# A change to a kernel

A Trainium2 kernel in raw Bass for eight cores. Each change is traced through the code before it is run; then its result is given, and at the end why.

## The inputs

From the reference program:

~~~python
D_MODEL = 1024
BATCH = 8
SEQ = 2048
DEPTH = 1
MLA_HEADS = 8
MLA_NOPE = 64
MLA_ROPE = 32
MLA_V = 64
Q_LORA = 384
KV_LORA = 256
ROPE_THETA = 10000.0
SWA_HEADS = 8
SWA_KV_HEADS = 2
SWA_HEAD_DIM = 64
WINDOW = 128
Q_BLOCK = 128
D_FF = 4 * D_MODEL
EPS = 1e-6
MIX_WIDTH = MLA_HEADS * MLA_V + SWA_HEADS * SWA_HEAD_DIM
SWA_Q_COLS = SWA_HEADS * SWA_HEAD_DIM
SWA_KV_COLS = SWA_KV_HEADS * SWA_HEAD_DIM
IN_COLS = Q_LORA + KV_LORA + MLA_ROPE + SWA_Q_COLS + 2 * SWA_KV_COLS
N_MOD = 6
kernel_name = "hybrid_mla_swa_sink_alibi_sqrelu_adaln"
def setup_inputs(seed: int = 0) -> dict:
    key = jax.random.key(seed)
    ks = jax.random.split(key, 20)
    n = jax.random.normal
    f32 = jnp.float32
    return {
        "x": n(ks[0], (BATCH, SEQ, D_MODEL), f32),
        "c": n(ks[1], (BATCH, D_MODEL), f32),
        "w_ada": n(ks[2], (DEPTH, D_MODEL, N_MOD * D_MODEL), f32) * D_MODEL ** -0.5,
        "b_ada": n(ks[3], (DEPTH, N_MOD * D_MODEL), f32) * 0.02,
        "norm_mix_g": 1.0 + 0.05 * n(ks[4], (DEPTH, D_MODEL), f32),
        "w_in": n(ks[5], (DEPTH, D_MODEL, IN_COLS), f32) * D_MODEL ** -0.5,
        "g_qa": 1.0 + 0.05 * n(ks[6], (DEPTH, Q_LORA), f32),
        "w_qb": n(ks[7], (DEPTH, Q_LORA, MLA_HEADS, MLA_NOPE + MLA_ROPE), f32) * Q_LORA ** -0.5,
        "g_kva": 1.0 + 0.05 * n(ks[8], (DEPTH, KV_LORA), f32),
        "w_kvb": n(ks[9], (DEPTH, KV_LORA, MLA_HEADS, MLA_NOPE + MLA_V), f32) * KV_LORA ** -0.5,
        "sinks": 0.5 * n(ks[10], (DEPTH, SWA_HEADS), f32),
        "w_o": n(ks[11], (DEPTH, MIX_WIDTH, D_MODEL), f32) * MIX_WIDTH ** -0.5,
        "norm_mlp_g": 1.0 + 0.05 * n(ks[12], (DEPTH, D_MODEL), f32),
        "w_up": n(ks[13], (DEPTH, D_MODEL, D_FF), f32) * D_MODEL ** -0.5,
        "w_down": n(ks[14], (DEPTH, D_FF, D_MODEL), f32) * D_FF ** -0.5,
        "final_g": 1.0 + 0.05 * n(ks[15], (D_MODEL,), f32),
    }
~~~

## The kernel

This version passes the check below. Parts that the changes do not touch are left out, as marked.

~~~python
import numpy as np
import concourse.bass as bass
import concourse.mybir as mybir
from concourse.bass_utils import run_bass_kernel_spmd
from contextlib import ExitStack
F32 = mybir.dt.float32
BF16 = mybir.dt.bfloat16
ALU = mybir.AluOpType
AF = mybir.ActivationFunctionType
T = 2048
D = 1024
NT = 16
KC = 8
NG = 4
EPS = 1e-6
NEG = -1.0e6
PH_ALL = "sa012x3yce"
def _sz(dt):
    return 2 if dt == BF16 else 4
class Alloc:
    def __init__(self, name, lo, hi, phases):
        self.name, self.lo, self.hi, self.phases = name, lo, hi, phases
        self.bufs = []
        self.overl = []
class Buf:
    __slots__ = ("name", "alloc", "w", "r", "dsem", "dcnt")
    def __init__(self, name, alloc=None):
        self.name, self.alloc = name, alloc
        self.w = None
        self.r = []
        self.dsem = None
        self.dcnt = 0
        if alloc is not None:
            alloc.bufs.append(self)
class Op:
    __slots__ = ("eng", "fn", "deps", "sig", "cnt", "dma", "dbuf", "dval")
    def __init__(self, eng, fn):
        self.eng, self.fn = eng, fn
        self.deps = []
        self.sig = False
        self.cnt = 0
        self.dma = False
        self.dbuf = None
        self.dval = 0
class Sched:
    ENGS = ["pe", "act", "dve", "pool", "sp"]
    def __init__(self):
        self.ops = {e: [] for e in self.ENGS}
        self.final = []
    def _add_dep(self, op, d, kind):
        if d is None or d is op:
            return
        if (not d.dma) and d.eng == op.eng:
            if op.eng == "pe" or op.eng == "sp":
                return
        op.deps.append((d, d.dbuf.dcnt if d.dma else 0))
# ... lines 57 to 74 left out
    def op(self, eng, fn, r=(), w=()):
        o = Op(eng, fn)
        self._collect(o, r, w)
        self.ops[eng].append(o)
        return o
    def dma(self, q, fn, key, r=(), w=()):
        o = Op(q, fn)
        o.dma = True
        o.dbuf = key
        self._collect(o, r, w)
        key.dcnt += 16
        o.dval = key.dcnt
        self.ops[q].append(o)
        return o
    def emit(self, nc, es, block, handles):
        sem_budget = [0]
        def newsem(name):
            sem_budget[0] += 1
            return es.enter_context(nc.semaphore(name))
# ... lines 94 to 114 left out
        def run(e, h):
            seen = {}
            for o in self.ops[e]:
                need = {}
                for (d, dv) in o.deps:
                    if d.dma:
                        k, v = d.dbuf.dsem, dv
                    else:
                        k, v = esem[d.eng], d.cnt
                    kk = k.num
                    if seen.get(kk, 0) >= v:
                        continue
                    if kk not in need or need[kk][1] < v:
                        need[kk] = (k, v)
                for kk, (k, v) in need.items():
                    h.wait_ge(k, v)
                    seen[kk] = v
                ins = o.fn(h)
                if o.dma:
                    ins.then_inc(o.dbuf.dsem, 16)
                elif o.sig:
                    ins.then_inc(esem[e], 1)
            if e == "sp":
                fin = {}
                for o in self.final:
                    kk = o.dbuf.dsem.num
                    if kk not in fin or fin[kk][1] < o.dval:
                        fin[kk] = (o.dbuf.dsem, o.dval)
                for kk, (k, v) in fin.items():
                    h.wait_ge(k, v)
        @block.tensor
        def _(h):
            run("pe", h)
        @block.scalar
        def _(h):
            run("act", h)
        @block.vector
        def _(h):
            run("dve", h)
        @block.gpsimd
        def _(h):
            run("pool", h)
        @block.sync
        def _(h):
            run("sp", h)
class Arena:
    def __init__(self, nbytes, plan):
        self.nbytes, self.plan = nbytes, plan
        self.allocs = []
        self.t = None
    def alloc(self, name, nbytes, phases):
        nbytes = (nbytes + 63) // 64 * 64
        lo = self.plan[name] if self.plan is not None else 0
        a = Alloc(name, lo, lo + nbytes, phases)
        if self.plan is not None:
            for o in self.allocs:
                if o.lo < a.hi and a.lo < o.hi:
                    assert not set(o.phases) & set(a.phases), (o.name, a.name)
                    o.overl.append(a)
                    a.overl.append(o)
        self.allocs.append(a)
        return a
    def ap(self, a, shape, dtype, byte_off=0, p0=0):
# ... lines 178 to 184 left out
        if dtype != BF16:
            v = v.bitcast(dtype)
        if len(shape) == 3:
            v = v.rearrange("p (a b) -> p a b", a=shape[1], b=shape[2])
        elif len(shape) == 4:
            v = v.rearrange("p (a b c) -> p a b c", a=shape[1], b=shape[2], c=shape[3])
        return v
def place(asked, nbytes):
    rnd = np.random.RandomState(1)
    for attempt in range(6000):
        amp = 0.5 + 2.0 * (attempt % 4)
        keys = [(a.phases == PH_ALL, (a.hi - a.lo) * (len(a.phases) if attempt % 3 == 2 else 1) * (1.0 + amp * rnd.rand())) for a in asked]
        cut = rnd.randint(2, len(PH_ALL))
        done, plan = [], {}
        for i in sorted(range(len(asked)), key=lambda i: keys[i], reverse=True):
            a = asked[i]
            size = a.hi - a.lo
            busy = sorted((l, h) for l, h, ph in done if ph & set(a.phases))
            if attempt % 2 and PH_ALL.index(a.phases[0]) >= cut:
                lo = nbytes - size
                for l, h in sorted(busy, key=lambda b: -b[1]):
# ... lines 206 to 219 left out
            plan[a.name] = lo
        if len(plan) == len(asked):
            return plan
    raise RuntimeError("no placement found")
SBUF_BYTES = 207 * 1024
def build_program(plan=None):
    nc = bass.Bass("TRN2", target_bir_lowering=False)
    S = Sched()
    AR = Arena(SBUF_BYTES, plan)
    def din(name, shape, dt=F32):
        return nc.dram_tensor(name, list(shape), dt, kind="ExternalInput").ap()
    xt_d = din("xt", [NG * 128, KC * 512])
    cols_d = din("cols", [128, 96])
    wada_d = din("wada", [24 * 128, 2048])
# ... lines 234 to 244 left out
    out_d = nc.dram_tensor("out", [NG * 128, KC * 512], F32, kind="ExternalOutput").ap()
    es = ExitStack()
    with es:
        AR.t = es.enter_context(nc.sbuf_tensor("arena", [128, AR.nbytes // 2], BF16))
        PS = es.enter_context(nc.psum_tensor("ps", [128, 8, 512], F32))
        bankb = [Buf(f"bank{i}") for i in range(8)]
        def bk(i, rows=None, cols=None):
            r0, r1 = rows if rows else (0, 128)
            c0, c1 = cols if cols else (0, 512)
            return PS[r0:r1, i, c0:c1]
        def region(name, shape, dtype, phases):
            free = 1
            for s in shape[1:]:
                free *= s
            a = AR.alloc(name, free * _sz(dtype), phases)
            return a, AR.ap(a, shape, dtype)
        def tile1(name, shape, dtype, phases):
            a, v = region(name, shape, dtype, phases)
            return v, Buf(name, a)
        IDENTB, bIDENT = tile1("identb", [128, 128], BF16, PH_ALL)
        ONESB, bONES = tile1("onesb", [128, 128], BF16, PH_ALL)
        EPSC, bEPS = tile1("epsc", [128, 1], F32, PH_ALL)
        a_MOD, MODCOL = region("modcol", [128, 48], F32, PH_ALL)
        bMOD = [Buf(f"mod{j}", a_MOD) for j in range(24)]
        COLS, bCOLS = tile1("cols", [128, 96], F32, PH_ALL)
        CCOL, BADA, GQKV, SINK = COLS[:, 0:8], COLS[:, 8:56], COLS[:, 80:85], COLS[:, 88:96]
        GCOLS = COLS[:, 56:80].rearrange("p (a b) -> p a b", a=3, b=8)
        GC1, bGC1 = tile1("gc1", [128, 8], F32, PH_ALL)
        GC2, bGC2 = tile1("gc2", [128, 8], F32, PH_ALL)
        SILU, bSILU = tile1("silu", [128, 8], BF16, PH_ALL)
        SHC, bSHC = tile1("shc", [128, 8, 2], BF16, PH_ALL)
        SHL, bSHL = tile1("shl", [128, 8], F32, PH_ALL)
        BCOL, bBCOL = tile1("bcol", [128, 16], F32, PH_ALL)
        BTMP, bBTMP = tile1("btmp", [128, 16, 2], F32, PH_ALL)
        SK8, bSK8 = tile1("sk8", [128, 8], F32, PH_ALL)
        H2T, bH2 = [], []
        WUP, bWUP, WDN, bWDN = [], [], [], []
        def mlp_weights(pu, pd):
            i = len(WUP)
            v, b = tile1(f"WUP{i}", [128, 8, 1024], BF16, pu)
            WUP.append(v)
            bWUP.append(b)
            v, b = tile1(f"WDN{i}", [128, 8, 1024], BF16, pd)
            WDN.append(v)
            bWDN.append(b)
        mlp_weights("ce", "ce")
        for g in range(NG):
            a, v = region(f"H2T{g}", [128, 8, 512], BF16, "ce")
            H2T.append(v)
            bH2.append([Buf(f"H2T{g}_{k}", a) for k in range(8)])
        SQ2, bSQ2 = [], []
        NSQ2 = 12
        for i in range(NSQ2):
            v, b = tile1(f"SQ2{i}", [128, 512], BF16, "3yce")
            SQ2.append(v)
            bSQ2.append(b)
        ACC2, bACC2 = tile1("ACC2", [128, 512], F32, "e")
        RX2, bRX2 = tile1("RX2", [128, 512], F32, "ce")
        TMP, bTMP = [], []
        for i in range(2):
            v, b = tile1(f"TMP{i}", [128, 512], F32, "ce")
            TMP.append(v)
            bTMP.append(b)
        MIXT, bMIXT = [], []
        for g in range(NG):
            a, v = region(f"MIXT{g}", [128, 8, 512], BF16, "012x3yc"[(0, 1, 2, 4)[g]:])
            MIXT.append(v)
            bMIXT.append([Buf(f"MIXT{g}_{c}", a) for c in range(4)] + [[Buf(f"MIXT{g}_s{n}", a) for n in range(4)]])
        X1T, bX1, bX1D = [], [], []
        for g in range(NG):
            a, v = region(f"X1T{g}", [128, 8, 512], F32, ("3yce", "yce", "ce", "ce")[g])
            X1T.append(v)
            bX1.append([Buf(f"X1T{g}_{k}", a) for k in range(8)])
            bX1D.append(Buf(f"X1D{g}", a))
        WO, bWO = tile1("WO", [128, 8, D], BF16, "3yc")
        mlp_weights("e", "e")
        UT, bUT = [], []
        for i in range(2):
            a, v = region(f"UT{i}", [128, 8, 512], BF16, "e")
            UT.append(v)
            bUT.append([Buf(f"UT{i}_{f}", a) for f in range(8)])
        K_, bK, V_E0, bV, bVones = [], [], [], [], []
        for g in range(NG):
            ph = ("a012x3y", "012x3y", "12x3y", "x3y")[g]
            a, v = region(f"K{g}", [128, 8, 512], BF16, ph)
            K_.append(v)
            bK.append([[Buf(f"K{g}_{h}n", a), Buf(f"K{g}_{h}p", a)] for h in range(8)])
# ... lines 332 to 335 left out
        a_SWK, SWK = region("SWK", [128, T], BF16, "a012x3y")
        bSWK = [Buf(f"SWK{g}", a_SWK) for g in range(NG)]
        a_SWV = AR.alloc("SWV", 16 * 192 * 2, "sa012x3y")
        bSWV = [Buf(f"SWV{t}", a_SWV) for t in range(NT)]
# ... lines 340 to 359 left out
        NQ = 12
# ... lines 361 to 379 left out
        NSQ = 6
# ... lines 381 to 396 left out
        TK = [LATF[:, i, :] for i in range(2)]
# ... lines 398 to 418 left out
        PSTR = AR.nbytes // 2
        arena_handle = AR.t
        def rap(off, dims, parts=128):
            return bass.AP(tensor=arena_handle, offset=off, ap=[[PSTR, parts]] + [list(d) for d in dims])
        def v_tile_out(t):
            return rap(V_E0[t // 4] + (t % 4) * 768, [[192, 4], [128, 2], [1, 64]])
        def vaug(t, h):
            return rap(V_E0[t // 4] + (t % 4) * 768 + (h // 2) * 192 + (0 if h % 2 == 0 else 64), [[1, 128]])
        def swv_tile_out(t):
            return rap(SWV_E0 + t * 192, [[128, 2], [1, 64]])
        def swvaug(t, kv):
            return rap(SWV_E0 + t * 192 + (0 if kv == 0 else 64), [[1, 128]])
        def bcast_row(d_ap, n):
            return bass.AP(tensor=d_ap.tensor, offset=d_ap.offset, ap=[[0, 128], [1, n]])
        def mm(bank, rows, cols, lhsT, rhs, start, stop, r):
            S.op("pe", lambda h: h.matmul(bk(bank, rows, cols), lhsT=lhsT, rhs=rhs, start=start, stop=stop),
                 r=r, w=[bankb[bank]])
        def rstd_rows(bank, dst, bdst, nf):
            S.op("act", lambda h: h.activation(out=dst, in_=bk(bank), func=AF.Ln, scale=1.0 / nf, bias=EPSC),
                 r=[bankb[bank], bEPS], w=[bdst])
            S.op("act", lambda h: h.activation(out=dst, in_=dst, func=AF.Exp, scale=-0.5), r=[bdst], w=[bdst])
        def copy_on(eng, out, in_, r, w):
            if eng == "act":
                S.op("act", lambda h: h.activation(out=out, in_=in_, func=AF.Copy), r=r, w=w)
            else:
                S.op(eng, lambda h: h.tensor_copy(out=out, in_=in_), r=r, w=w)
        def ada_dma(n2, slot):
            S.dma("pool", lambda h: h.dma_start(out=WAD[slot].rearrange("p a b -> p (a b)"),
                                                in_=wada_d[n2 * 128:(n2 + 1) * 128, :]), bWAD[slot], w=[bWAD[slot]])
        def ada_items(n2, slot, bank, nxt=None):
            items = []
            for half in range(2):
                def go(half=half):
                    for k in range(8):
                        mm(bank, None, (half, half + 1), WAD[slot][:, k, half * 128:(half + 1) * 128], SILU[:, k:k + 1],
                           k == 0, k == 7, [bSILU, bWAD[slot]])
                    if half == 1:
                        S.op("dve", lambda h: h.tensor_tensor(out=MODCOL[:, 2 * n2:2 * n2 + 2], in0=bk(bank, None, (0, 2)),
                                                              in1=BADA[:, 2 * n2:2 * n2 + 2], op=ALU.add),
                             r=[bankb[bank], bCOLS], w=[bMOD[n2]])
                        if nxt is not None:
                            ada_dma(nxt, slot)
                items.append(go)
            return items
        sq_ctr = [0]
        def x_dma(G, after=()):
            for i in range(2):
                S.dma("sp", lambda h, i=i: h.dma_start(
                    out=XT[:, 4 * i:4 * i + 4, :].rearrange("p a b -> p (a b)"),
                    in_=xt_d[G * 128:(G + 1) * 128, i * 2048:(i + 1) * 2048]), bXD[i], r=list(after),
                      w=[bXD[i]] + bXT[4 * i:4 * i + 4])
        def x_square(k):
            S.op("act", lambda h: h.activation(out=SQX[k], in_=XT[:, k, :], func=AF.Square),
                 r=[bXD[k // 4], bXT[k]], w=[bSQX[k]])
        def x_sum(k, bank):
            mm(bank, None, None, ONESB, SQX[k], k == 0, k == 7, [bONES, bSQX[k]])
            if k == 7:
                rstd_rows(bank, RX, bRX, D)
        def x_scale(k):
            S.op("dve", lambda h: h.scalar_tensor_tensor(out=HT[:, k, :], in0=XT[:, k, :], scalar=GC1[:, k:k + 1],
                                                         in1=RX, op0=ALU.mult, op1=ALU.mult),
                 r=[bXD[k // 4], bXT[k], bRX, bGC1], w=[bHT[k]])
        class Rot:
            def __init__(self, banks):
                self.banks, self.i = banks, 0
            def next(self):
                b = self.banks[self.i % len(self.banks)]
                self.i += 1
                return b
        hold = [None]
        def group(rot, rows, cols, pairs, after):
            st = {}
            items = []
            n = len(pairs)
            for i, (l, rr_, bufs) in enumerate(pairs):
                def go(i=i, l=l, rr_=rr_, bufs=bufs):
                    if i == 0:
                        st["b"] = rot.next()
                    mm(st["b"], rows, cols, l, rr_, i == 0, i == n - 1, bufs)
                    if i == n - 1:
                        if hold[0] is None:
                            after(st["b"])
                        else:
                            hold[0].append(lambda: after(st["b"]))
                items.append(go)
            return items
        def proj(rot, blk, after):
            return group(rot, None, None, [(WIN[blk][:, k, :], HT[:, k, :], [bWIN[blk], bHT[k]]) for k in range(8)], after)
        def it(fs, cost=1.0, tag=None):
            return [(cost, f, tag if i == len(fs) - 1 else None) for i, f in enumerate(fs)]
        def swa_streams(G, rot):
            def plus(eng, out, in_, m, r, w):
                if eng == "act":
                    S.op("act", lambda h: h.activation(out=out, in_=in_, func=AF.Identity, bias=BCOL[:, m:m + 1]), r=r + [bBCOL], w=w)
                else:
                    S.op("dve", lambda h: h.tensor_scalar(out=out, in0=in_, scalar1=BCOL[:, m:m + 1], scalar2=None, op0=ALU.add),
                         r=r + [bBCOL], w=w)
            def swk_after(b):
                plus("act" if G == 0 else "dve", SWK[:, G * 512:(G + 1) * 512], bk(b), 5, [bankb[b]], [bSWK[G]])
            def swq_after(c4):
                def f(b):
                    plus("act" if c4 % 2 == 0 or G == 0 else "dve", SWQ[:, :, c4, :],
                         bk(b).rearrange("p (a b) -> p a b", a=4, b=128), 6 + c4, [bankb[b]], [bSWQ[c4]])
                return f
            def swv_after(t):
                def f(b):
                    S.op("dve", lambda h: h.tensor_tensor(
                        out=swv_tile_out(t), in0=bk(b, None, (0, 128)).rearrange("p (a b) -> p a b", a=2, b=64),
                        in1=BIASV.rearrange("p (a b) -> p a b", a=2, b=64), op=ALU.add), r=[bankb[b], bBIASV], w=[bSWV[t]])
                return f
# ... lines 529 to 537 left out
        def ada_stream(n2, rot):
            nxt = n2 + 2 if n2 + 2 < 24 else None
            st = {}
            def half(i):
                if i == 0:
                    st["it"] = ada_items(n2, n2 % 2, rot.next(), nxt)
                st["it"][i]()
            return [(2.5, lambda: half(0), None), (2.5, lambda: half(1), None)]
        def pool_sum(acc, bacc, sqs, bsqs, i, n):
            if i == 0:
                return
            first = (sqs[0], [bsqs[0]]) if i == 1 else (acc, [bacc])
            out = (sqs[1], [bsqs[1]]) if i == n - 1 else (acc, [bacc])
            S.op("pool", lambda h: h.tensor_tensor(out=out[0], in0=first[0], in1=sqs[1], op=ALU.add),
                 r=first[1] + [bsqs[1]], w=out[1])
        square_items = [(2.0, lambda k=k: x_square(k), None) for k in range(8)]
        def x_sum_stream(rot):
            st = {}
            def go(k):
                if k == 0:
                    st["b"] = rot.next()
                x_sum(k, st["b"])
            return it([lambda k=k: go(k) for k in range(8)])
        def csx_load(G):
            S.dma("sp", lambda h: h.dma_start(out=CSX, in_=csx_d[:, G * 512:(G + 1) * 512]), bCSX, w=[bCSX])
# ... lines 563 to 565 left out
                def f(b):
                    s = sq_ctr[0] % NSQ
                    sq_ctr[0] += 1
                    lat[m] = s
                    if m < 2:
                        S.op("act", lambda h: h.activation(out=LATF[:, m, :], in_=bk(b), func=AF.Identity, bias=BCOL[:, m:m + 1]),
                             r=[bankb[b], bBCOL], w=[bLF[m]])
                    else:
                        S.op("act", lambda h: h.activation(out=QRAW[:, m - 2, :], in_=bk(b), func=AF.Identity,
                                                           scale=GQKV[:, m - 2:m - 1], bias=BCOL[:, 10 + m:11 + m]),
                             r=[bankb[b], bCOLS, bBCOL], w=[bQR[m - 2]])
                    S.op("act", lambda h: h.activation(out=SQ[s], in_=bk(b), func=AF.Square, bias=BCOL[:, m:m + 1]),
                         r=[bankb[b], bBCOL], w=[bSQ[s]])
# ... lines 579 to 583 left out
                    def go(j=j, m=m):
                        if j == 0:
                            st["b"] = rot.next()
                        mm(st["b"], None, None, ONESB, SQ[lat[m]], j == 0, j == len(ms) - 1, [bONES, bSQ[lat[m]]])
                        if j == len(ms) - 1:
                            rstd_rows(st["b"], RR[i], bRR[i], nf)
                            then()
                    out.append(go)
                return out
            def kv_norm():
                for m in range(2):
                    S.op("dve", lambda h, m=m: h.scalar_tensor_tensor(out=KVN[:, m, :], in0=LATF[:, m, :], scalar=GQKV[:, 3 + m:4 + m],
                                                                      in1=RR[0], op0=ALU.mult, op1=ALU.mult),
                         r=[bLF[m], bRR[0], bCOLS], w=[bKN[m]])
            def q_norm():
                S.op("dve", lambda h: h.tensor_tensor(out=CSX, in0=CSX, in1=RR[1], op=ALU.mult),
                     r=[bCSX, bRR[1]], w=[bCSX])
            def rope_after(b):
                for i in range(2):
                    r0 = 64 + 32 * i
                    S.op("dve", lambda h, i=i, r0=r0: h.scalar_tensor_tensor(
                        out=TK[i][64:96, :], in0=bk(b, (r0, r0 + 32)), scalar=BCOL[r0:r0 + 32, 10:11], in1=CSX[r0:r0 + 32, :],
                        op0=ALU.add, op1=ALU.mult), r=[bankb[b], bCSX, bBCOL], w=[bTK[i]])
            def rope_add():
                for i in range(2):
                    r0 = 64 + 32 * i
                    S.op("dve", lambda h, r0=r0: h.tensor_tensor(out=KPE[r0:r0 + 32, :], in0=TK[0][64:96, :],
                                                                in1=TK[1][64:96, :], op=ALU.add),
                         r=bTK, w=[bKPE])
            def rope_copy(h0):
                for hh in range(h0, h0 + 4):
                    S.op("dve", lambda h, hh=hh: h.tensor_copy(out=K_[G][64:128, hh, :], in_=KPE[64:128, :]),
                         r=[bKPE], w=[bK[G][hh][1]])
            def k_after(hp):
                def f(b):
                    for half in range(2):
                        hh = 2 * hp + half
                        copy_on("dve" if half and G > 0 else "act", K_[G][0:64, hh, :], bk(b, (half * 64, half * 64 + 64)),
                                [bankb[b]], [bK[G][hh][0]])
                return f
            def v_after(t):
                def f(b):
                    copy_on("dve", v_tile_out(t), bk(b).rearrange("p (a b c) -> p a b c", a=4, b=2, c=64),
                            [bankb[b]], [bV[G][t % 4]])
                return f
            def q_after(hh):
                qs = (G * 8 + hh) % NQ
                def f(b):
                    S.op("dve", lambda h: h.tensor_tensor(out=QG[qs], in0=bk(b), in1=CSX, op=ALU.mult),
                         r=[bankb[b], bCSX], w=[bQG[qs]])
                return f
            def v_ones():
                S.op("pool", lambda h: h.memset(rap(V_E0[G] + 64, [[192, 16], [1, 64]]), 1.0), w=[bVones[G]])
# ... lines 637 to 649 left out
        def run_items(items):
            for _, f, _ in items:
                f()
# ... lines 653 to 658 left out
        first = [4, 5, 6, 7, 0, 1, 2, 3]
        def win_dma(blk):
            S.dma("pool", lambda h: h.dma_start(out=WIN[blk].rearrange("p a b -> p (a b)"),
                                                in_=win_d[blk * 128:(blk + 1) * 128, :]), bWIN[blk], w=[bWIN[blk]])
# ... lines 663 to 740 left out
        def bias_v(bank):
            for k in range(8):
                for i in range(2):
                    mm(bank, None, (0, 128), SHB[:, i, k, :], WIN[10][:, k, :], k == 0 and i == 0, k == 7 and i == 1,
                       [bSHB, bWIN[10]])
            S.op("dve", lambda h: h.tensor_copy(out=BIASV, in_=bk(bank, None, (0, 128))), r=[bankb[bank]], w=[bBIASV])
# ... lines 747 to 755 left out
        MLA_SCALE = float(96 ** -0.5)
        SWA_SCALE = 0.125
        SPAIRS = [(0, 1), (2, 3)]
        OBANKS = [4, 5]
        LAG = 2
# ... lines 761 to 820 left out
        def emit_exp(u):
# ... lines 822 to 830 left out
            if i1 - i0 == 2:
                S.op("act", lambda h: h.activation(out=PT[p][:, :, c0:c1], in_=PS[:, b0:b0 + 2, c0:c1], func=AF.Exp, scale=sc),
                     r=[bankb[b0], bankb[b0 + 1]], w=[bPT[p]])
            else:
                S.op("act", lambda h: h.activation(out=PT[p][:, i0, c0:c1], in_=bk(b0 + i0, None, (c0, c1)), func=AF.Exp, scale=sc),
                     r=[bankb[b0 + i0]], w=[bPT[p]])
        def norm_pair(nl, out_ap, in_num, in_ld, w):
            S.op("act", lambda h: h.activation(out=LD[nl], in_=LD[nl], func=AF.Exp, scale=-1.0), r=bLD[nl], w=bLD[nl])
            S.op("pool", lambda h: h.tensor_tensor(out=out_ap, in0=in_num, in1=in_ld, op=ALU.mult),
                 r=bNUM[nl] + bLD[nl], w=w)
        def emit_pv(u):
            p, ob = u.pt, u.ob
            if u.kind == "mla":
                for i, (j, idx, c0, c1, q0) in enumerate(u.pv):
                    S.op("pe", lambda h, j=j, idx=idx, c0=c0, c1=c1, q0=q0, st=u.first and i == 0,
                         sp_=u.last and i == len(u.pv) - 1: h.matmul(
                             bk(ob, None, (q0, q0 + c1 - c0)), lhsT=vaug(j, u.h), rhs=PT[p][:, idx, c0:c1], start=st, stop=sp_,
                             skip_group_check=True),
                         r=[bV[j // 4][j % 4], bVones[j // 4], bPT[p]], w=[bankb[ob]])
                if not u.last:
                    return
                odd = u.h % 2
# ... lines 853 to 859 left out
                def later():
                    S.op("act", lambda h: h.activation(out=LD[nl][u_lo[0]:u_lo[1], :], in_=bk(ob, u_dn), func=AF.Ln),
                         r=[bankb[ob]], w=[bLD[nl][odd]])
                    if odd:
                        hp = u.h // 2
                        norm_pair(nl, MIXT[u.G][:, hp, :], NUM[nl], LD[nl], [bMIXT[u.G][hp]])
                deferred.append(later)
            else:
                n, kv = u.n, u.kv
                idxs = (0, 1) if n > 0 else (1,)
                for ii, idx in enumerate(idxs):
                    tkt = n - 1 + idx
                    mm(ob, None, None, swvaug(tkt, kv), PT[p][:, idx, :], ii == 0, ii == len(idxs) - 1,
                       [bSWV[tkt], bSWVones, bPT[p]])
                if kv == 0:
# ... lines 875 to 882 left out
                def later():
                    S.op("act", lambda h: h.activation(out=LD[nl], in_=LD[nl], func=AF.Ln), r=bLD[nl], w=bLD[nl])
                    q4 = lambda v: v.rearrange("p (g q) -> p g q", g=4, q=128)
                    norm_pair(nl, MIXT[u.G][:, 4:8, (n % 4) * 128:(n % 4 + 1) * 128], q4(NUM[nl]), q4(LD[nl]),
                              [bMIXT[u.G][4][n % 4]])
                if kv:
                    deferred.append(later)
        def load_up(q):
            s_ = q % 2
            for i in range(2):
                S.dma("pool", lambda h, i=i: h.dma_start(
                    out=WUP[s_][:, 4 * i:4 * i + 4, :].rearrange("p a b -> p (a b)"),
                    in_=wup_d[q * 128:(q + 1) * 128, i * 4096:(i + 1) * 4096]), bWUP[s_], w=[bWUP[s_]] if i == 0 else [])
        def load_down(q):
            s_ = q % 2
            for i in range(2):
                S.dma("pool", lambda h, i=i: h.dma_start(
                    out=WDN[s_][:, 4 * i:4 * i + 4, :].rearrange("p a b -> p (a b)"),
                    in_=wdn_d[q * 128:(q + 1) * 128, i * 4096:(i + 1) * 4096]), bWDN[s_], w=[bWDN[s_]] if i == 0 else [])
        def load_pass(q):
            load_up(q)
            load_down(q)
# ... lines 905 to 907 left out
        def run_deferred():
            while deferred:
                deferred.pop(0)()
        done = set()
        budget = [0.0]
        def pop():
            c, f, tag = filler.pop(0)
            f()
            if tag:
                done.add(tag)
            return c
        def fill(c):
            budget[0] += c
            while filler and budget[0] >= filler[0][0]:
                budget[0] -= pop()
        def need(tag):
            while tag not in done:
                pop()
                budget[0] = 0.0
        def push_unit(u, c):
            emit_scores(u)
            emit_exp(u)
            run_deferred()
            fill(c / 2)
            pending.append(u)
            if len(pending) > LAG:
                emit_pv(pending.pop(0))
            fill(c / 2)
# ... lines 936 to 938 left out
        def x1_dma(G):
            S.dma("sp", lambda h: h.dma_start(out=X1T[G].rearrange("p a b -> p (a b)"), in_=xt_d[G * 128:(G + 1) * 128, :]),
                  bX1D[G], w=[bX1D[G]] + bX1[G])
        def flat(ls):
            return [x for l in ls for x in l]
        def spread(pe, side):
            out, n, m, d = [], len(pe), len(side), 0
            for i, x in enumerate(pe):
                out.append(x)
                while d < m and (d + 1) * n <= (i + 1) * m:
                    out.append(side[d])
                    d += 1
            return out + side[d:]
        scale_items = [(3.5, lambda k=k: x_scale(k), None) for k in range(8)]
        done |= {("qp", 0, 0), ("qp", 0, 1)} | {("qp", g, h_) for g in range(1, NG) for h_ in range(8)}
        sq2 = {}
        sq2_ctr = [0]
        def square_of(G, k, eng="act", tree=False):
            s = sq2_ctr[0] % NSQ2
            sq2_ctr[0] += 1
            sq2[(G, k)] = s
            if eng == "act":
                S.op("act", lambda h: h.activation(out=SQ2[s], in_=X1T[G][:, k, :], func=AF.Square), r=[bX1[G][k]], w=[bSQ2[s]])
            else:
                S.op("pool", lambda h: h.tensor_tensor(out=SQ2[s], in0=X1T[G][:, k, :], in1=X1T[G][:, k, :], op=ALU.mult),
                     r=[bX1[G][k]], w=[bSQ2[s]])
            if tree:
                s0 = sq2[(G, max(k - 1, 0))]
                pool_sum(ACC2, bACC2, [SQ2[s0], SQ2[s]], [bSQ2[s0], bSQ2[s]], k, 8)
        def wo_items(G, rot, eng):
            mix = [([bMIXT[G][c]] if c < 4 else bMIXT[G][4]) for c in range(8)]
            items = []
            for fb in range(8):
                def after(b, fb=fb):
                    S.op("dve", lambda h: h.scalar_tensor_tensor(
                        out=X1T[G][:, fb, :], in0=bk(b), scalar=MODCOL[:, 16 + fb:17 + fb], in1=X1T[G][:, fb, :],
                        op0=ALU.mult, op1=ALU.add), r=[bankb[b], bMOD[8 + fb // 2], bX1D[G], bX1[G][fb]], w=[bX1[G][fb]])
                    square_of(G, fb, eng)
                items += it(group(rot, None, None, [(WO[:, c, fb * 128:(fb + 1) * 128], MIXT[G][:, c, :], mix[c] + [bWO])
                                                    for c in range(8)], after))
            return items
        def c_wo(G, between=None):
            for i, (_, f, _) in enumerate(wo_items(G, rotC, "act")):
                if i == 24 and between:
                    between()
                f()
        def adas(a, b):
            return [ada_stream(n2, rotB) for n2 in range(a, b)]
        for G in range(NG):
            swap = [(0.0, lambda G=G: csx_load(G + 1), None)]
            xnext = [(0.0, lambda G=G: x_dma(G + 2), None)] if G + 2 < NG else []
            scales = [[x] for x in scale_items]
            if G == 0:
                bq = [(5.0, lambda: bias_cols([6, 7, 8, 9], rotB.next()), None)]
                bv = [(5.0, lambda: bias_v(rotB.next()), None)]
                groups = [qp[2], qp[3], bq, swq_[0], swq_[1]]
                groups += spread([swq_[2], swq_[3], bv, swv_[0], qp[4]], [[x] for x in square_items])
                groups += [x_sum_stream(rotB), flat(swv_[1:])] + spread(qp[5:], scales) + [swap, xnext]
            else:
                k_, q_, v_ = swa_streams(G, rotB)
                groups = [swap] + [k_] + q_ + v_
                if G + 1 < NG:
                    groups += spread([[]] * 3, scales) + [xnext]
            if G + 1 < NG:
                lats, kvstat, kr, rope, qstat, kp, vp, qp = a_streams(G + 1, rotB)
                body = lats + [kvstat, kr, qstat] + rope
                if G == 2:
                    filler += flat(spread(groups + body, adas(20, 24)) + kp + vp + qp)
                else:
                    body = spread(body[3:], [[x] for x in square_items])
                    later = lats[:3] + body + kp + vp + qp[:5] + [x_sum_stream(rotB)] + qp[5:]
                    if G == 0:
# ... lines 1011 to 1013 left out
            else:
                filler += flat(groups[1:])
                S.dma("pool", lambda h: h.dma_start(out=WO.rearrange("p a b -> p (a b)"), in_=wo_d), bWO, w=[bWO])
                x1_dma(0)
                filler.append((0.0, lambda: x1_dma(1), None))
                filler += wo_items(0, rotB, "pool")
            order = []
            for hp in range(4):
                for hh in (2 * hp, 2 * hp + 1):
                    order += mla_units(G, hh)
                ns = [hp] if G + 1 < NG else [[], [0], [1], [2, 3]][hp]
                for n_ in ns:
                    for kv in range(2):
                        u = Unit()
                        u.kind, u.G, u.n, u.kv = "swa", G, 4 * G + n_, kv
                        u.ob = OBANKS[ctr["ob"] % 2]
                        ctr["ob"] += 1
                        order.append(u)
            left = len(order)
            for u in order:
                need(("swa", u.n) if u.kind == "swa" else ("qp", G, u.h))
                push_unit(u, sum(c for c, _, _ in filler) / left)
                left -= 1
            while filler:
                pop()
        while pending:
            emit_pv(pending.pop(0))
            run_deferred()
        S.op("dve", lambda h: h.scalar_tensor_tensor(out=GC2, in0=MODCOL[:, 32:40], scalar=1.0, in1=GCOLS[:, 1, :],
                                                     op0=ALU.add, op1=ALU.mult), r=bMOD[16:20] + [bCOLS], w=[bGC2])
        for g in range(2, NG):
            x1_dma(g)
        load_pass(0)
        rotC = Rot([0, 1, 2, 3])
        rotS = Rot([4, 5])
        def sums(G, tree=False):
            b = rotS.next()
            for k in ((7,) if tree else range(8)):
                s = sq2[(G, k)]
                mm(b, None, None, ONESB, SQ2[s], tree or k == 0, k == 7, [bONES, bSQ2[s]])
            rstd_rows(b, RX2, bRX2, D)
        tmp_ctr = [0]
        def c_norm(G):
            sums(G)
            for k in range(8):
                t_ = tmp_ctr[0] % 2
                tmp_ctr[0] += 1
                S.op("dve", lambda h, k=k, t_=t_: h.scalar_tensor_tensor(
                    out=TMP[t_], in0=X1T[G][:, k, :], scalar=GC2[:, k:k + 1], in1=RX2, op0=ALU.mult, op1=ALU.mult),
                     r=[bX1[G][k], bGC2, bRX2], w=[bTMP[t_]])
                S.op("act", lambda h, k=k, t_=t_: h.activation(out=H2T[G][:, k, :], in_=TMP[t_], func=AF.Identity,
                                                              bias=MODCOL[:, 24 + k:25 + k]),
                     r=[bTMP[t_], bMOD[12 + k // 2]], w=[bH2[G][k]])
        rotU = Rot([0, 1, 2, 3])
        rotD = Rot([4, 5, 6, 7])
        rt_ctr = [0]
        def mlp_up(q, G):
            s_, us = q % 2, (q * 4 + G) % 2
            for fc in range(8):
                b = rotU.next()
                for k in range(8):
                    mm(b, None, None, WUP[s_][:, k, fc * 128:(fc + 1) * 128], H2T[G][:, k, :], k == 0, k == 7,
                       [bWUP[s_], bH2[G][k]])
                rs = rt_ctr[0] % 2
                rt_ctr[0] += 1
                S.op("act", lambda h, b=b, rs=rs: h.activation(out=TMP[rs], in_=bk(b), func=AF.Relu), r=[bankb[b]], w=[bTMP[rs]])
                S.op("act", lambda h, rs=rs, fc=fc: h.activation(out=UT[us][:, fc, :], in_=TMP[rs], func=AF.Square),
                     r=[bTMP[rs]], w=[bUT[us][fc]])
        def mlp_down(q, G, between=None):
            s_, us = q % 2, (q * 4 + G) % 2
            for fb in range(8):
                if fb == 3 and between:
                    between()
                b = rotD.next()
                for fc in range(8):
                    mm(b, None, None, WDN[s_][:, fc, fb * 128:(fb + 1) * 128], UT[us][:, fc, :], fc == 0, fc == 7,
                       [bWDN[s_], bUT[us][fc]])
                S.op("dve", lambda h, b=b, fb=fb: h.scalar_tensor_tensor(
                    out=X1T[G][:, fb, :], in0=bk(b), scalar=MODCOL[:, 40 + fb:41 + fb], in1=X1T[G][:, fb, :],
                    op0=ALU.mult, op1=ALU.add), r=[bankb[b], bMOD[20 + fb // 2], bX1[G][fb]], w=[bX1[G][fb]])
                if q == 3:
                    square_of(G, fb, tree=G < NG - 1)
        def final(G):
            sums(G, G < NG - 1)
            for k in range(8):
                S.op("dve", lambda h, k=k: h.scalar_tensor_tensor(out=X1T[G][:, k, :], in0=X1T[G][:, k, :],
                                                                  scalar=GCOLS[:, 2, k:k + 1], in1=RX2, op0=ALU.mult, op1=ALU.mult),
                     r=[bX1[G][k], bCOLS, bRX2], w=[bX1[G][k]])
                if k % 2:
                    od = S.dma("sp", lambda h, k=k: h.dma_start(
                        out=out_d[G * 128:(G + 1) * 128, (k - 1) * 512:(k + 1) * 512],
                        in_=X1T[G][:, k - 1:k + 1, :].rearrange("p a b -> p (a b)")), bX1[G][k], r=[bX1[G][k - 1], bX1[G][k]])
                    S.final.append(od)
        for G in range(1, NG):
            c_wo(G, lambda G=G: c_norm(G - 1))
        load_pass(1)
        mlp_up(0, 0)
        c_norm(NG - 1)
        seq = [(q, G) for q in range(4) for G in range(NG)]
        for i, (q, G) in enumerate(seq):
            if i + 1 < len(seq):
                mlp_up(*seq[i + 1])
            mlp_down(q, G, (lambda G=G: final(G - 1)) if q == 3 and G > 0 else None)
            if G == NG - 1 and q + 2 < 4:
                load_pass(q + 2)
        final(NG - 1)
        block = es.enter_context(nc.Block())
        S.emit(nc, es, block, None)
    return nc
def _host_consts():
    identf = np.eye(128, dtype=np.float32)
    i = np.arange(32)
    freqs = 10000.0 ** (-(i % 16).astype(np.float64) / 16.0)
    ang = freqs[:, None] * np.arange(T, dtype=np.float64)[None, :]
    sgn = np.where(i < 16, -1.0, 1.0)[:, None]
    csx = np.concatenate([np.ones((64, T)), np.cos(ang), np.sin(ang) * sgn], axis=0).astype(np.float32)
    tk = np.arange(128)[:, None]
    tq = np.arange(128)[None, :]
    tri = np.where(tk <= tq, 0.0, NEG)
    tri = np.concatenate([tri, tri], axis=1).astype(np.float32)
    smask = np.zeros((128, 2, 2, 4, 128), dtype=np.float32)
    for kv in range(2):
        for g in range(4):
            h = kv * 4 + g
            slope = 2.0 ** (-(h + 1))
            d_own = (tq - tk).astype(np.float64)
            d_prev = (128 + tq - tk).astype(np.float64)
            smask[:, 1, kv, g, :] = np.where(tk <= tq, -slope * d_own * 8.0, NEG)
            smask[:, 0, kv, g, :] = np.where(tk > tq, -slope * d_prev * 8.0, NEG)
    return identf, csx, tri, smask.reshape(128, 2048)
def _tiles(w, nblk, bc):
    c = w.shape[0] // 128
    return np.ascontiguousarray(w.reshape(c, 128, nblk, bc).transpose(2, 1, 0, 3).reshape(nblk * 128, c * bc))
_NC_CACHE = {}
def kernel(x, c, w_ada, b_ada, norm_mix_g, w_in, g_qa, w_qb, g_kva, w_kvb, sinks,
# ... lines 1149 to 1174 left out
    for b in range(8):
        m = dict(shared)
        m["xt"] = np.ascontiguousarray(x[b].reshape(NG, 512, KC, 128).transpose(0, 3, 2, 1).reshape(NG * 128, KC * 512))
        cols = np.zeros((128, 96), dtype=np.float32)
        cols[:, 0:8] = c[b].reshape(8, 128).T
# ... lines 1180 to 1184 left out
        in_maps.append(m)
    if "nc" not in _NC_CACHE:
        _NC_CACHE["nc"] = build_program(place(build_program(), SBUF_BYTES))
    nc = _NC_CACHE["nc"]
    res = run_bass_kernel_spmd(nc, in_maps, core_ids=list(range(8)))
    outs = []
    for b in range(8):
        o = np.asarray(res.results[b]["out"], dtype=np.float32).reshape(NG, 128, KC, 512)
        outs.append(o.transpose(0, 3, 2, 1).reshape(T, D))
    return np.stack(outs, axis=0)
~~~

## The check

Each version is built for the chip and then run in the instruction-level simulator with its race detector on. The run must end, and the outputs must be finite and agree with the reference within bounds. A version can fail by a data race, a semaphore race, a deadlock, NaN or inf, wrong values, a read of memory that it has not written, or a refusal by the build. The simulator fills memory that was never written with NaN and refuses most reads of bytes that still belong to an earlier tile. The race detector takes semaphore waits and drains, with what follows from them, as order. Queue order serves between TensorE's matmuls and transposes, except in the row-tile case below; on another engine it does not order a compute instruction's write after an earlier compute instruction's read, whatever the distance. It also counts as data races, when nothing orders them, two engines on one PSUM bank and 32-partition quadrant, reads included; two matmuls from different row tiles of one tiling mode into one bank and quadrant; and two Pool instructions in which different Q7 cores both read or both write the same 16 partitions, the cores being counted from each operand's start partition. A wait on an engine's compute instruction covers its earlier compute instructions. Most reads of SBUF or PSUM bytes last written under another tensor's name are refused, padding included.

## Change 1, to the kernel above

~~~diff
--- before.py
+++ after.py
@@ -293,7 +293,7 @@
             H2T.append(v)
             bH2.append([Buf(f"H2T{g}_{k}", a) for k in range(8)])
         SQ2, bSQ2 = [], []
-        NSQ2 = 12
+        NSQ2 = 11
         for i in range(NSQ2):
             v, b = tile1(f"SQ2{i}", [128, 512], BF16, "3yce")
             SQ2.append(v)
@@ -301,7 +301,7 @@
         ACC2, bACC2 = tile1("ACC2", [128, 512], F32, "e")
         RX2, bRX2 = tile1("RX2", [128, 512], F32, "ce")
         TMP, bTMP = [], []
-        for i in range(2):
+        for i in range(3):
             v, b = tile1(f"TMP{i}", [128, 512], F32, "ce")
             TMP.append(v)
             bTMP.append(b)
@@ -977,10 +977,10 @@
                 items += it(group(rot, None, None, [(WO[:, c, fb * 128:(fb + 1) * 128], MIXT[G][:, c, :], mix[c] + [bWO])
                                                     for c in range(8)], after))
             return items
-        def c_wo(G, between=None):
+        def c_wo(G, between=()):
             for i, (_, f, _) in enumerate(wo_items(G, rotC, "act")):
-                if i == 24 and between:
-                    between()
+                if i % 8 == 0 and 3 <= i // 8 < 3 + len(between):
+                    between[i // 8 - 3]()
                 f()
         def adas(a, b):
             return [ada_stream(n2, rotB) for n2 in range(a, b)]
@@ -1053,17 +1053,25 @@
                 mm(b, None, None, ONESB, SQ2[s], tree or k == 0, k == 7, [bONES, bSQ2[s]])
             rstd_rows(b, RX2, bRX2, D)
         tmp_ctr = [0]
+        def in_parts(first, one, n):
+            def turn(i):
+                if i == 0:
+                    first()
+                else:
+                    for k in range((i - 1) * 8 // n, i * 8 // n):
+                        one(k)
+            return [lambda i=i: turn(i) for i in range(n + 1)]
         def c_norm(G):
-            sums(G)
-            for k in range(8):
-                t_ = tmp_ctr[0] % 2
+            def one(k):
+                t_ = tmp_ctr[0] % 3
                 tmp_ctr[0] += 1
-                S.op("dve", lambda h, k=k, t_=t_: h.scalar_tensor_tensor(
+                S.op("dve", lambda h: h.scalar_tensor_tensor(
                     out=TMP[t_], in0=X1T[G][:, k, :], scalar=GC2[:, k:k + 1], in1=RX2, op0=ALU.mult, op1=ALU.mult),
                      r=[bX1[G][k], bGC2, bRX2], w=[bTMP[t_]])
-                S.op("act", lambda h, k=k, t_=t_: h.activation(out=H2T[G][:, k, :], in_=TMP[t_], func=AF.Identity,
-                                                              bias=MODCOL[:, 24 + k:25 + k]),
+                S.op("act", lambda h: h.activation(out=H2T[G][:, k, :], in_=TMP[t_], func=AF.Identity,
+                                                   bias=MODCOL[:, 24 + k:25 + k]),
                      r=[bTMP[t_], bMOD[12 + k // 2]], w=[bH2[G][k]])
+            return in_parts(lambda: sums(G), one, 4)
         rotU = Rot([0, 1, 2, 3])
         rotD = Rot([4, 5, 6, 7])
         rt_ctr = [0]
@@ -1074,16 +1082,16 @@
                 for k in range(8):
                     mm(b, None, None, WUP[s_][:, k, fc * 128:(fc + 1) * 128], H2T[G][:, k, :], k == 0, k == 7,
                        [bWUP[s_], bH2[G][k]])
-                rs = rt_ctr[0] % 2
+                rs = rt_ctr[0] % 3
                 rt_ctr[0] += 1
                 S.op("act", lambda h, b=b, rs=rs: h.activation(out=TMP[rs], in_=bk(b), func=AF.Relu), r=[bankb[b]], w=[bTMP[rs]])
                 S.op("act", lambda h, rs=rs, fc=fc: h.activation(out=UT[us][:, fc, :], in_=TMP[rs], func=AF.Square),
                      r=[bTMP[rs]], w=[bUT[us][fc]])
-        def mlp_down(q, G, between=None):
+        def mlp_down(q, G, between=()):
             s_, us = q % 2, (q * 4 + G) % 2
             for fb in range(8):
-                if fb == 3 and between:
-                    between()
+                if 3 <= fb < 3 + len(between):
+                    between[fb - 3]()
                 b = rotD.next()
                 for fc in range(8):
                     mm(b, None, None, WDN[s_][:, fc, fb * 128:(fb + 1) * 128], UT[us][:, fc, :], fc == 0, fc == 7,
@@ -1093,30 +1101,42 @@
                     op0=ALU.mult, op1=ALU.add), r=[bankb[b], bMOD[20 + fb // 2], bX1[G][fb]], w=[bX1[G][fb]])
                 if q == 3:
                     square_of(G, fb, tree=G < NG - 1)
+                    if G == NG - 1 and fb % 3 == 2:
+                        S.op("act", lambda h, fb=fb: h.activation(out=X1T[G][:, fb, :], in_=X1T[G][:, fb, :], func=AF.Copy,
+                                                                  scale=GCOLS[:, 2, fb:fb + 1]),
+                             r=[bX1[G][fb], bCOLS], w=[bX1[G][fb]])
         def final(G):
-            sums(G, G < NG - 1)
-            for k in range(8):
-                S.op("dve", lambda h, k=k: h.scalar_tensor_tensor(out=X1T[G][:, k, :], in0=X1T[G][:, k, :],
-                                                                  scalar=GCOLS[:, 2, k:k + 1], in1=RX2, op0=ALU.mult, op1=ALU.mult),
-                     r=[bX1[G][k], bCOLS, bRX2], w=[bX1[G][k]])
-                if k % 2:
-                    od = S.dma("sp", lambda h, k=k: h.dma_start(
-                        out=out_d[G * 128:(G + 1) * 128, (k - 1) * 512:(k + 1) * 512],
-                        in_=X1T[G][:, k - 1:k + 1, :].rearrange("p a b -> p (a b)")), bX1[G][k], r=[bX1[G][k - 1], bX1[G][k]])
+            last = G == NG - 1
+            def one(k):
+                if last and k % 3 == 2:
+                    S.op("pool", lambda h: h.tensor_tensor(out=X1T[G][:, k, :], in0=X1T[G][:, k, :], in1=RX2, op=ALU.mult),
+                         r=[bX1[G][k], bRX2], w=[bX1[G][k]])
+                else:
+                    S.op("dve", lambda h: h.scalar_tensor_tensor(
+                        out=X1T[G][:, k, :], in0=X1T[G][:, k, :], scalar=GCOLS[:, 2, k:k + 1], in1=RX2, op0=ALU.mult, op1=ALU.mult),
+                         r=[bX1[G][k], bCOLS, bRX2], w=[bX1[G][k]])
+                k0 = k if last else k - 1
+                if last or k % 2:
+                    od = S.dma("sp", lambda h: h.dma_start(
+                        out=out_d[G * 128:(G + 1) * 128, k0 * 512:(k + 1) * 512],
+                        in_=X1T[G][:, k0:k + 1, :].rearrange("p a b -> p (a b)")), bX1[G][k], r=bX1[G][k0:k + 1])
                     S.final.append(od)
+            return in_parts(lambda: sums(G, not last), one, 4)
         for G in range(1, NG):
-            c_wo(G, lambda G=G: c_norm(G - 1))
+            c_wo(G, c_norm(G - 1))
         load_pass(1)
         mlp_up(0, 0)
-        c_norm(NG - 1)
+        for f in c_norm(NG - 1):
+            f()
         seq = [(q, G) for q in range(4) for G in range(NG)]
         for i, (q, G) in enumerate(seq):
             if i + 1 < len(seq):
                 mlp_up(*seq[i + 1])
-            mlp_down(q, G, (lambda G=G: final(G - 1)) if q == 3 and G > 0 else None)
+            mlp_down(q, G, final(G - 1) if q == 3 and G > 0 else ())
             if G == NG - 1 and q + 2 < 4:
                 load_pass(q + 2)
-        final(NG - 1)
+        for f in final(NG - 1):
+            f()
         block = es.enter_context(nc.Block())
         S.emit(nc, es, block, None)
     return nc
~~~

### Trace

1. The diff in order.
 - `NSQ2 = 11`: one fewer [128,512] BF16 slot in phases "3yce".
 - `range(3)` for `TMP`: one more 2048-byte F32 tile in phases "ce".
 - `c_wo`: `between` becomes a list, called at item indices 24, 32, 40, 48, 56.
 - `in_parts` is new; `c_norm` becomes five callables, with `TMP` modulo 3.
 - `mlp_up`: `TMP` modulo 3.
 - `mlp_down`: list `between` at fb 3 to 7; for q 3, G 3, fb 2 and 5, an added ScalarE in-place scaling of `X1T`.
 - `final`: five callables; in the last group k 2 and 5 go to Pool and stores are one per k.
 - Call sites follow.

2. Slot ring of squares. Does an eleventh-slot wrap overwrite a square before its sum is issued? `s = sq2_ctr[0] % NSQ2`. Group 0 takes counters 0..7. In `c_wo(1)`, fb 0, 1, 2 end at items 7, 15, 23 and take counters 8, 9, 10. At item 24 `between[0]()` runs before `f()`, so `sums(0)` reads slots 0..7 while 8..10 hold group 1. That is 8 + 3 = 11 live slots, exactly the ring. Counter 11, slot 0, comes at item 31, after the eight summing matmuls are in the op list. For G = 3, group 2 holds counters 16..23 and fb 0..2 take 24..26: slots 5..10, 0, 1, then 2, 3, 4, all distinct. `sums(3)` follows only `mlp_up(0, 0)`, which makes no square. The count fits with nothing spare.

3. Squares in the last pass. Counters run on from 32. For G < 3 the tree is used: `pool_sum` at k = 1 reads slots of k 0 and 1, later k read `ACC2` and their own slot, and k = 7 writes its own slot. `sums(G, True)` reads only k = 7, three squares later. Group 3 uses no tree and reads eight consecutive counters, 56..63, eight distinct slots modulo 11. The preceding `final(2)` reads counter 55, slot 0, at fb 3 of group 3, when 56..58 (slots 1, 2, 3) are taken. Slot 0 is free of reuse there.

4. Turns of `in_parts`. With n = 4, turn 0 calls `first`; turn 1 covers k 0, 1; turn 2 covers k 2, 3; turn 4 covers k 6, 7. All eight appear once. In `c_wo`, `i // 8` runs 3..7 with 64 items, indexing 0..4. In `mlp_down`, fb 3..7 gives the same five. No turn is lost. `k`, `t_`, `k0` are locals of each `one` call, so the removed default arguments in the lambdas do not bind late. The lambda for the ScalarE scaling binds `fb=fb`.

5. `RX2` now lives across more instructions. Is it rewritten before its last reader is recorded? In `c_wo(G)` it is written at item 24 and read through turn 4 at item 56; the next write is in `c_wo(G+1)`, or in `c_norm(NG - 1)`. In the last pass `final(2)` ends at fb 7 of the final `mlp_down`, and only then does `final(3)` write. Every reader lists `bRX2`, the writers in `rstd_rows` list it in `w`.

6. PSUM. `sums` takes bank 4 or 5 from `rotS`. In the c phase the projections use 0..3. In the last pass `rotD` also uses 4..7, but turn 0 runs before `b = rotD.next()`, between complete eight-matmul groups, and its eight (or one) matmuls are contiguous with start on the first. The evacuation by Ln reads `bankb[bank]`, and a later matmul names the same `bankb` in `w`. No group is split by turns 1 to 4, as they issue no matmul.

7. Added ScalarE operation. Neighbours on that engine for fb 2: Square of `X1T[3][:,2,:]` by `square_of`, then Copy with per-partition scale in place. Is the square taken from unscaled data? The Square comes first, and queue order alone would not order a write after a read. The Copy lists `bX1` in `r` and `w`; `_add_dep` returns early only for `pe` and `sp`, so an act-on-act dependency gets a wait. `_collect` is left out, so its treatment of earlier readers cannot be quoted; the tracker keeps `w` and `r` per `Buf`, and `rstd_rows` relies on same-engine tracking too. The earlier DVE update is a writer of the same `Buf`.

8. Legality of that operand. `GCOLS[:, 2, fb:fb + 1]` is a [128,1] F32 SBUF column loaded as `COLS`; the latent projection already passes a column as `scale` with Identity. The Trainium skill's ScalarE activation page gives out = func(scale·in + bias) with a [128,1] pointer scale. Its tables page says Copy has operand handling of its own, without saying a pointer scale is barred. No bias is passed, so Copy meets no pointer bias. Some doubt stays here.

9. Pool multiply for k 2, 5 in `final(3)`. It reads `X1T` scaled by g and `RX2`, both F32 SBUF, 128 partitions from partition 0, with no PSUM operand. Product: x·g·rstd, equal to the DVE form for other k. The sets match: fb % 3 == 2 and k % 3 == 2 both give 2 and 5, both only for group 3. Each Q7 core stays on its own partitions, so the Pool-to-Pool core hazard has no crossing.

10. Stores. For groups 0..2, odd k stores `k-1:k+1` with `r=bX1[G][k0:k + 1]`, two buffers as before. For group 3, k stores columns k·512 to (k+1)·512 from one plane, reading `bX1[3][k]`. All eight are appended to `S.final`, each with its own key, so no two in-flight stores share a count. Four extra semaphore keys result; semaphore creation is left out, but the visible keys are below the 256 on the core, of which some are reserved.

11. `TMP` ring. `tmp_ctr` and `rt_ctr` are separate, so `mlp_up(0, 0)` and `c_norm(3)` can pick the same tile; `bTMP` carries both orders. TMP2 is written by DVE or ScalarE before each read, inside its phases.

12. Space, phase e from printed regions: constants 1728, two WUP/WDN pairs 65536, H2T 32768, SQ2 11264, ACC2 2048, RX2 2048, TMP 6144, X1T 65536, UT 16384: 203456 of 211968. Phase c: 1728 + 32768 + 32768 + 11264 + 2048 + 6144 + 65536 + 32768 + 16384 = 201408. Net growth is 1024 bytes in c and e, and phases 3 and y lose 1024. Whether the search in `place` finds a packing cannot be settled, part of it being left out.

13. Deadlock: every dependency points to an op recorded earlier in one program sequence, and the reordered turns keep that property.

14. Weighing. The tightest new access is the write of slot (counter + 11) against `sums(G - 1)`, closed by `between` running before `f()` at item 24. Remaining doubts are packing and the pointer scale on Copy. The forecast is a pass.

Verdict before the run: it passes the check (chance of passing: 87 in 100).

### Result

The version passed the check. It also gave the right result on a Trainium2 chip.

## Why change 1 passed

A near version was refused by the build:

~~~text
ValueError: I-8398: Engine Pool is invalid for TensorScalarPtr instruction. Must be DVE. A scalar_tensor_tensor runs only on the Vector engine (DVE), and the compiler refuses the program. Use nc.vector.scalar_tensor_tensor
  line 154, in emit: @block.gpsimd
  line 156, in _: run("pool", h)
  line 132, in run: ins = o.fn(h)
  line 1107, in <lambda>: S.op("pool" if last and k % 3 == 2 else "dve", lambda h: h.scalar_tensor_tensor(
~~~

From that version to this one:

~~~diff
--- before.py
+++ after.py
@@ -1102,10 +1102,18 @@
                 if q == 3:
                     square_of(G, fb, tree=G < NG - 1)
+                    if G == NG - 1 and fb % 3 == 2:
+                        S.op("act", lambda h, fb=fb: h.activation(out=X1T[G][:, fb, :], in_=X1T[G][:, fb, :], func=AF.Copy,
+                                                                  scale=GCOLS[:, 2, fb:fb + 1]),
+                             r=[bX1[G][fb], bCOLS], w=[bX1[G][fb]])
         def final(G):
             last = G == NG - 1
             def one(k):
-                S.op("pool" if last and k % 3 == 2 else "dve", lambda h: h.scalar_tensor_tensor(
-                    out=X1T[G][:, k, :], in0=X1T[G][:, k, :], scalar=GCOLS[:, 2, k:k + 1], in1=RX2, op0=ALU.mult, op1=ALU.mult),
-                     r=[bX1[G][k], bCOLS, bRX2], w=[bX1[G][k]])
+                if last and k % 3 == 2:
+                    S.op("pool", lambda h: h.tensor_tensor(out=X1T[G][:, k, :], in0=X1T[G][:, k, :], in1=RX2, op=ALU.mult),
+                         r=[bX1[G][k], bRX2], w=[bX1[G][k]])
+                else:
+                    S.op("dve", lambda h: h.scalar_tensor_tensor(
+                        out=X1T[G][:, k, :], in0=X1T[G][:, k, :], scalar=GCOLS[:, 2, k:k + 1], in1=RX2, op0=ALU.mult, op1=ALU.mult),
+                         r=[bX1[G][k], bCOLS, bRX2], w=[bX1[G][k]])
                 k0 = k if last else k - 1
                 if last or k % 2:
~~~

The change could most easily have broken at the Pool multiply of `final(3)`. It needs x·g·rstd for k 2 and 5, a tile times a per-partition column times a tile. The near version issued that as one `scalar_tensor_tensor` with `"pool" if last and k % 3 == 2 else "dve"`. The build refused it: "Engine Pool is invalid for TensorScalarPtr instruction. Must be DVE." The rule comes from the message. That Pool takes `tensor_tensor` is shown by the code, where `pool_sum` and `norm_pair` already issue it, and by the Trainium skill's GPSIMD page.

This version splits the product. ScalarE does `func=AF.Copy` with `scale=GCOLS[:, 2, fb:fb + 1]` in place, and Pool does `tensor_tensor(... in1=RX2, op=ALU.mult)`. Both conditions select 2 and 5 of group 3, so g enters once. The Copy is issued after `square_of`, so the norm is taken from unscaled data; both name `bX1[G][fb]`, although `_collect` is left out.

The square ring also holds. In `c_wo`, `between[i // 8 - 3]()` first runs at item 24 before `f()`, with 8 + 3 = 11 slots live, exactly `NSQ2`. A smaller ring is not run.

The trace in hindsight. The forecast was right. Steps 2 and 9 decided it, but step 9 closed the Pool multiply on memory, product and partitions. It did not ask whether Pool accepts the instruction type, which is where the near version failed.

Step 7: "returns early only for `pe` and `sp`" omits the earlier `if d is None or d is op: return`. Its finding stands, since neither case is the act-on-act dependency.

Steps 7 and 13 rest partly on `_collect`, and steps 10 and 12 on left-out lines of `emit` and `place`. The sums 203456 and 201408 recount correctly. The result settles the two open doubts: a packing was found, and Copy took a pointer scale.

To carry over. When work moves from the Vector engine to Pool, check that Pool accepts that instruction type: by the message, `scalar_tensor_tensor` runs only on the Vector engine. If the operation is split, check that the scaling comes after every read of the unscaled data and covers the same indices as the second half.
